# A change to a kernel

A Trainium2 kernel in Tile for eight cores. Each change is traced through the code before it is run; then its result is given, and at the end why.

## The inputs

From the reference program:

~~~python
D_MODEL = 2048
BATCH = 1
SEQ = 256
DEPTH = 1
ATTN_HEADS = 8
HEAD_DIM = 128
ATTN_WIDTH = ATTN_HEADS * HEAD_DIM
CONV_WIDTH = D_MODEL // 2
CONV_K = 3
MOBA_BLOCK = 256
MOBA_TOP_K = 3
QUERY_CHUNK = 64
D_FF = 4 * D_MODEL
PLE_DIM = 256
RMS_EPS = 1e-6
IN_SIZES = (ATTN_WIDTH, ATTN_WIDTH, ATTN_WIDTH, CONV_WIDTH, CONV_WIDTH, CONV_WIDTH, D_MODEL, D_MODEL)
IN_COLS = sum(IN_SIZES)
kernel_name = 'hybrid_moba_shortconv_block'
_drawn_inputs = setup_float32
def setup_float32(seed: int = 0) -> dict:
    key = jax.random.key(0)
    ks = jax.random.split(key, 16)
    f32 = jnp.float32
    def nrm(k, shape, scale):
        return jax.random.normal(k, shape, f32) * scale
    def gain(k, shape):
        return 1.0 + 0.05 * jax.random.normal(k, shape, f32)
    return {
        'x': nrm(ks[0], (BATCH, SEQ, D_MODEL), 1.0),
        'p': nrm(ks[1], (DEPTH, BATCH, SEQ, PLE_DIM), 1.0),
        'g_mix': gain(ks[2], (DEPTH, D_MODEL)),
        'w_in': nrm(ks[3], (DEPTH, D_MODEL, IN_COLS), D_MODEL ** -0.5),
        'g_q': gain(ks[4], (DEPTH, HEAD_DIM)),
        'g_k': gain(ks[5], (DEPTH, HEAD_DIM)),
        'w_conv': nrm(ks[6], (DEPTH, CONV_K, CONV_WIDTH), CONV_K ** -0.5),
        'w_attn_out': nrm(ks[7], (DEPTH, ATTN_WIDTH, D_MODEL), ATTN_WIDTH ** -0.5),
        'w_conv_out': nrm(ks[8], (DEPTH, CONV_WIDTH, D_MODEL), CONV_WIDTH ** -0.5),
        'w_o': nrm(ks[9], (DEPTH, D_MODEL, D_MODEL), D_MODEL ** -0.5),
        'g_mlp': gain(ks[10], (DEPTH, D_MODEL)),
        'w_up': nrm(ks[11], (DEPTH, D_MODEL, D_FF), D_MODEL ** -0.5),
        'w_down': nrm(ks[12], (DEPTH, D_FF, D_MODEL), D_FF ** -0.5),
        'g_ple': gain(ks[13], (DEPTH, D_MODEL)),
        'w_ple_gate': nrm(ks[14], (DEPTH, D_MODEL, D_MODEL), D_MODEL ** -0.5),
        'w_ple_proj': nrm(ks[15], (DEPTH, PLE_DIM, D_MODEL), PLE_DIM ** -0.5),
    }
def setup_float32(seed=0):
    import zlib
    import numpy as np
    out = dict(_drawn_inputs(seed))
    spreads = {}
    factors = {'g_q': 8.0, 'g_k': 8.0, 'g_ple': 23.076}
    for name, (base, spread) in spreads.items():
        noise = np.random.default_rng([zlib.crc32(name.encode()), seed]).standard_normal(out[name].shape)
        drawn = base * np.exp(spread * noise) if base else spread * noise
        out[name] = __import__('jax').numpy.asarray(drawn.astype(out[name].dtype))
    for name, factor in factors.items():
        out[name] = (out[name] * factor).astype(out[name].dtype)
    return out
def setup_inputs():
    return {k: jnp.asarray(v).astype(jnp.bfloat16) for k, v in setup_float32(0).items()}
~~~

## The kernel

This version passes the check below.

~~~python
import concourse.bass as bass
from concourse import mybir
BF = mybir.dt.bfloat16
F32 = mybir.dt.float32
ALU = mybir.AluOpType
ACTF = mybir.ActivationFunctionType
AX = mybir.AxisListType
G = [list(range(8))]
A8 = ("core_a", "core_b", "hbm")
EPS = 1e-6
NEG = -1e30
def input_shard_spec():
    return {
        "w_attn_out": (None, None, A8),
        "w_conv_out": (None, None, A8),
        "w_o": (None, None, A8),
        "w_up": (None, None, A8),
        "w_down": (None, A8, None),
        "w_ple_gate": (None, None, A8),
        "w_ple_proj": (None, None, A8),
        "w_conv": (None, None, A8),
        "g_mlp": (None, A8),
        "g_ple": (None, A8),
    }
def kernel(tc, ins, outs):
    nc = tc.nc
    out = outs[0]
    pid = nc.sync.partition_id()
    pid_a = nc.scalar.partition_id()
    V, S, P, T = nc.vector, nc.scalar, nc.gpsimd, nc.tensor
    SYNC = mybir.DependencyInfo(mybir.DependencyClass.Sync, mybir.DependencyReason.DATA)
    with tc.sbuf_pool(name="w", bufs=1) as wp, tc.sbuf_pool(name="ar", bufs=1) as ar, tc.sbuf_pool(name="sb", bufs=1) as sb, tc.psum_pool(name="ps", bufs=6) as ps, tc.psum_pool(name="pt", bufs=2) as pt:
        uid = [0]
        def tl(shape, dt=F32, pool=sb, tag=None):
            uid[0] += 1
            kw = {"tag": tag} if tag else {}
            return pool.tile(shape, dt, name=f"t{uid[0]}", **kw)
        def at_(off, shape, dt=F32):
            uid[0] += 1
            return ar.tile(shape, dt, name=f"a{uid[0]}", offset=off)
        def mmp(shape, dt=F32):
            uid[0] += 1
            return ps.tile(shape, dt, name=f"m{uid[0]}", tag="mm")
        def smp(shape, dt=F32):
            uid[0] += 1
            return pt.tile(shape, dt, name=f"s{uid[0]}", tag="sm")
        idf = tl([128, 128])
        P.memset(idf[:], 0.0)
        P.affine_select(out=idf[:], in_=idf[:], compare_op=ALU.not_equal, fill=1.0, base=0, pattern=[[-1, 128]], channel_multiplier=1)
        idb = tl([128, 128], BF)
        P.tensor_copy(out=idb[:], in_=idf[:])
        mask = tl([128, 384])
        P.memset(mask[:], 0.0)
        for o in (0, 256):
            P.affine_select(out=mask[:, o:o + 128], in_=mask[:, o:o + 128], compare_op=ALU.is_ge, fill=NEG, base=0, pattern=[[-1, 128]], channel_multiplier=1)
        inv128 = tl([128, 128], BF)
        P.memset(inv128[:], 1.0 / 128)
        epsc = tl([128, 1])
        P.memset(epsc[:], EPS)
        mhalf = tl([128, 2])
        P.memset(mhalf[:], -0.5)
        onec = tl([128, 2], BF)
        P.memset(onec[:], 1.0)
        loads = []
        def load(dst, src, gated=True, eng=None):
            d = (eng or nc.sync).dma_start(out=dst, in_=src)
            if gated:
                if len(loads) >= 2:
                    tc.add_manual_dep(d.ins, loads[-2].ins.name, SYNC, reason="pace")
                loads.append(d)
            return d
        xt = at_(40 * 1024, [128, 2, 2048], BF)
        xv = ins["x"][0].rearrange("(t p) c -> p t c", p=128)
        for q in range(4):
            load(xt[:, :, 512 * q:512 * q + 512], xv[:, :, 512 * q:512 * q + 512], gated=False)
        gr = tl([32, 128], BF)
        P.memset(gr[:], 0.0)
        load(gr[0:16, :], ins["g_mix"][0].rearrange("(k p) -> k p", p=128), False, S)
        load(gr[16:18, :], ins["g_mlp"][0].rearrange("(k p) -> k p", p=128), False, S)
        load(gr[18:20, :], ins["g_ple"][0].rearrange("(k p) -> k p", p=128), False, S)
        load(gr[20:21, :], ins["g_q"][:, :], False, S)
        load(gr[21:22, :], ins["g_k"][:, :], False, S)
        load(gr[22:25, :], ins["w_conv"][0], False, S)
        wz = {}
        def load_z(nm, base, off, w):
            wz[nm] = at_(off * 1024, [128, 16, w], BF)
            load(wz[nm][:], ins["w_in"][0, :, bass.ds(pid * w + base, w)].rearrange("(k p) c -> p k c", p=128))
        for i, nm in enumerate(("q", "k", "v")):
            load_z(nm, 1024 * i, 4 * i, 128)
        xo = tl([128, 2, 256], BF)
        load(xo[:], ins["x"][0, :, bass.ds(pid_a * 256, 256)].rearrange("(t p) c -> p t c", p=128), False, S)
        pn = tl([128, 2, 256], BF)
        load(pn[:], ins["p"][0, 0].rearrange("(t p) c -> p t c", p=128), False, S)
        wpp = tl([128, 2, 256], BF, wp)
        load(wpp[:], ins["w_ple_proj"][0].rearrange("(k p) c -> p k c", p=128), False, S)
        for nm, i in (("cc", 4), ("cx", 5), ("cb", 3)):
            load_z(nm, 1024 * i, 4 * i, 128)
        load_z("ga", 6144, 24, 256)
        load_z("gc", 8192, 32, 256)
        wao = tl([128, 8, 256], BF, wp)
        load(wao[:], ins["w_attn_out"][0].rearrange("(k p) c -> p k c", p=128))
        wco = tl([128, 8, 256], BF, wp)
        load(wco[:], ins["w_conv_out"][0].rearrange("(k p) c -> p k c", p=128))
        wo = tl([128, 16, 256], BF, wp)
        load(wo[:], ins["w_o"][0].rearrange("(k p) c -> p k c", p=128))
        wup = []
        for i in range(8):
            w = tl([128, 2, 1024], BF, wp)
            load(w[:], ins["w_up"][0, 256 * i:256 * i + 256, :].rearrange("(k p) c -> p k c", p=128))
            wup.append(w)
        wdn = []
        for i in range(8):
            w = tl([128, 2048], BF, wp) if i < 6 else at_((32 + 4 * (i - 6)) * 1024, [128, 2048], BF)
            load(w[:], ins["w_down"][0, 128 * i:128 * i + 128, :])
            wdn.append(w)
        wg = at_(24 * 1024, [128, 16, 256], BF)
        load(wg[:], ins["w_ple_gate"][0].rearrange("(k p) c -> p k c", p=128))
        gps = smp([128, 32], BF)
        T.transpose(gps[:], gr[:], idb[0:32, 0:32])
        gT = tl([128, 32])
        V.tensor_copy(out=gT[:], in_=gps[:])
        gqs = tl([128, 1])
        V.tensor_scalar(out=gqs[:], in0=gT[:, 20:21], scalar1=128.0 ** -0.5, scalar2=None, op0=ALU.mult)
        hT = at_(48 * 1024, [128, 16, 256], BF)
        ssx = tl([128, 2, 4])
        junk = tl([128, 512], BF)
        for q in range(4):
            tp = mmp([128, 4, 256], BF)
            for k in range(4):
                for t in range(2):
                    T.transpose(tp[:, k, 128 * t:128 * t + 128], xt[:, t, 512 * q + 128 * k:512 * q + 128 * k + 128], idb[:])
            V.tensor_tensor(out=hT[:, 4 * q:4 * q + 4, :], in0=tp[:], in1=gT[:, 4 * q:4 * q + 4].unsqueeze(2).to_broadcast([128, 4, 256]), op=ALU.mult)
            for t in range(2):
                S.activation(out=junk[:], in_=xt[:, t, 512 * q:512 * q + 512], func=ACTF.Square, accum_out=ssx[:, t, q:q + 1])
        ms = tl([128, 2])
        V.tensor_reduce(out=ms[:], in_=ssx[:], axis=AX.X, op=ALU.add)
        V.tensor_scalar(out=ms[:], in0=ms[:], scalar1=1.0 / 2048, scalar2=EPS, op0=ALU.mult, op1=ALU.add)
        rstd = tl([128, 2])
        P.tensor_tensor(out=rstd[:], in0=ms[:], in1=mhalf[:], op=ALU.pow)
        def bcast_rows(dst, col):
            rep = tl([128, 128], tag="rep")
            V.tensor_copy(out=rep[:], in_=col.to_broadcast([128, 128]))
            bp = smp([128, 128])
            T.matmul(bp[:], rep[:], idf[:], start=True, stop=True)
            V.tensor_copy(out=dst, in_=bp[:])
        rbc = tl([128, 256])
        for t in range(2):
            bcast_rows(rbc[:, 128 * t:128 * t + 128], rstd[:, t:t + 1])
        rbc2 = tl([128, 256])
        V.tensor_tensor(out=rbc2[:], in0=rbc[:], in1=rbc[:], op=ALU.mult)
        def zmm(nm, c0=0, t0=0, tn=256, dst=None):
            p_ = dst if dst is not None else mmp([128, tn])[:]
            for k in range(16):
                T.matmul(p_, wz[nm][:, k, c0:c0 + 128], hT[:, k, t0:t0 + tn], start=(k == 0), stop=(k == 15))
            return p_
        qk = at_(40 * 1024, [128, 2, 256])
        V.tensor_tensor(out=qk[:, 0, :], in0=zmm("q"), in1=rbc[:], op=ALU.mult)
        V.tensor_tensor(out=qk[:, 1, :], in0=zmm("k"), in1=rbc[:], op=ALU.mult)
        sqk = at_(42 * 1024, [128, 2, 256], BF)
        S.activation(out=sqk[:], in_=qk[:], func=ACTF.Square)
        vp = mmp([128, 2, 128])
        for t in range(2):
            for k in range(16):
                T.matmul(vp[:, t, :], hT[:, k, 128 * t:128 * t + 128], wz["v"][:, k, :], start=(k == 0), stop=(k == 15))
        vn = tl([128, 2, 128], BF)
        for t in range(2):
            S.activation(out=vn[:, t, :], in_=vp[:, t, :], func=ACTF.Copy, scale=rstd[:, t:t + 1])
        msp = mmp([128, 512])
        T.matmul(msp[:], inv128[:], sqk[:].rearrange("p a b -> p (a b)"), start=True, stop=True)
        rqk = at_(43 * 1024, [128, 2, 256])
        S.activation(out=rqk[:].rearrange("p a b -> p (a b)"), in_=msp[:], func=ACTF.Ln, bias=epsc[:])
        S.activation(out=rqk[:], in_=rqk[:], func=ACTF.Exp, scale=-0.5)
        qkn = at_(45 * 1024, [128, 2, 256])
        V.scalar_tensor_tensor(out=qkn[:, 0, :], in0=qk[:, 0, :], scalar=gqs[:], in1=rqk[:, 0, :], op0=ALU.mult, op1=ALU.mult)
        V.scalar_tensor_tensor(out=qkn[:, 1, :], in0=qk[:, 1, :], scalar=gT[:, 21:22], in1=rqk[:, 1, :], op0=ALU.mult, op1=ALU.mult)
        cc_p = zmm("cc")
        scp = mmp([128, 384])
        T.matmul(scp[:, 0:128], qkn[:, 0, 0:128], qkn[:, 1, 0:128], start=True, stop=True)
        T.matmul(scp[:, 128:384], qkn[:, 0, 128:256], qkn[:, 1, :], start=True, stop=True)
        sm = at_(0, [128, 384])
        V.tensor_tensor(out=sm[:], in0=scp[:], in1=mask[:], op=ALU.add)
        nm_ = tl([128, 2])
        V.tensor_reduce(out=nm_[:, 0:1], in_=sm[:, 0:128], axis=AX.X, op=ALU.max, negate=True)
        V.tensor_reduce(out=nm_[:, 1:2], in_=sm[:, 128:384], axis=AX.X, op=ALU.max, negate=True)
        pr = at_(1536, [128, 384])
        lsum = tl([128, 2])
        S.activation(out=pr[:, 0:128], in_=sm[:, 0:128], func=ACTF.Exp, bias=nm_[:, 0:1], accum_out=lsum[:, 0:1])
        S.activation(out=pr[:, 128:384], in_=sm[:, 128:384], func=ACTF.Exp, bias=nm_[:, 1:2], accum_out=lsum[:, 1:2])
        cx_p = zmm("cx")
        rl = tl([128, 2])
        V.reciprocal(out=rl[:], in_=lsum[:])
        pb = at_(3072, [128, 384], BF)
        V.tensor_scalar(out=pb[:, 0:128], in0=pr[:, 0:128], scalar1=rl[:, 0:1], scalar2=None, op0=ALU.mult)
        V.tensor_scalar(out=pb[:, 128:384], in0=pr[:, 128:384], scalar1=rl[:, 1:2], scalar2=None, op0=ALU.mult)
        ptp = mmp([128, 3, 128], BF)
        for i in range(3):
            T.transpose(ptp[:, i, :], pb[:, 128 * i:128 * i + 128], idb[:])
        pT = at_(3072 + 768, [128, 3, 128], BF)
        V.tensor_copy(out=pT[:], in_=ptp[:])
        ov = mmp([128, 256])
        T.matmul(ov[:, 0:128], vn[:, 0, :], pT[:, 0, :], start=True, stop=True)
        T.matmul(ov[:, 128:256], vn[:, 0, :], pT[:, 1, :], start=True, stop=False)
        T.matmul(ov[:, 128:256], vn[:, 1, :], pT[:, 2, :], start=False, stop=True)
        at = tl([128, 256], BF)
        S.activation(out=at[:], in_=ov[:], func=ACTF.Copy)
        r1a = tl([128, 8, 256], BF)
        r1c = tl([128, 8, 256], BF)
        r2 = [tl([128, 8, 256], BF) for _ in range(2)]
        r3 = [tl([128, 8, 256], BF) for _ in range(2)]
        r3s = [tl([128, 8, 1]) for _ in range(2)]
        r4 = [[tl([128, 8, 128], BF) for _ in range(2)] for _ in range(2)]
        r5 = [[tl([128, 8, 128], BF) for _ in range(2)] for _ in range(2)]
        r5s = [tl([128, 8, 1]) for _ in range(2)]
        r6 = [tl([128, 8, 256], BF) for _ in range(2)]
        shared = [r1a, r1c, *r2, *r3, *r3s, *r4[0], *r4[1], *r5[0], *r5[1], *r5s, *r6]
        with tc.collective(replica_groups=G, shared_outs=[b[:] for b in shared], sems=len(shared)) as cx:
            slot = {id(b): s for b, s in zip(shared, cx.sems)}
            def gather(dst, src):
                inc = cx.remote_dma_broadcast_einops(dst[:], src, remote_sem=slot[id(dst)], repeat="R p f -> S p R f")
                cx.wait_inc(slot[id(dst)], inc, acquire=[dst[:]])
            def a2a(dst, src):
                inc = cx.remote_dma_broadcast_einops(dst[:], src, remote_sem=slot[id(dst)], rearrange="R p S f -> S p R f")
                cx.wait_inc(slot[id(dst)], inc, acquire=[dst[:]])
            gather(r1a, at[:])
            cb_p = zmm("cb")
            ca = at_(5 * 1024, [128, 256])
            V.tensor_tensor(out=ca[:], in0=cc_p, in1=rbc2[:], op=ALU.mult)
            u = at_(6 * 1024, [128, 258])
            P.memset(u[:, 0:2], 0.0)
            V.tensor_tensor(out=u[:, 2:258], in0=cx_p, in1=ca[:], op=ALU.mult)
            cy = at_(8 * 1024, [128, 256])
            V.tensor_scalar(out=cy[:], in0=u[:, 0:256], scalar1=gT[:, 22:23], scalar2=None, op0=ALU.mult)
            V.scalar_tensor_tensor(out=cy[:], in0=u[:, 1:257], scalar=gT[:, 23:24], in1=cy[:], op0=ALU.mult, op1=ALU.add)
            V.scalar_tensor_tensor(out=cy[:], in0=u[:, 2:258], scalar=gT[:, 24:25], in1=cy[:], op0=ALU.mult, op1=ALU.add)
            cbs = at_(9 * 1024, [128, 256])
            V.tensor_tensor(out=cbs[:], in0=cb_p, in1=rbc[:], op=ALU.mult)
            cv = tl([128, 256], BF)
            V.tensor_tensor(out=cv[:], in0=cbs[:], in1=cy[:], op=ALU.mult)
            gather(r1c, cv[:])
            xop = smp([128, 2, 256], BF)
            for j in range(2):
                for t in range(2):
                    T.transpose(xop[:, j, 128 * t:128 * t + 128], xo[:, t, 128 * j:128 * j + 128], idb[:])
            xoT = tl([128, 2, 256])
            V.tensor_copy(out=xoT[:], in_=xop[:])
            pTp = smp([128, 2, 256], BF)
            for j in range(2):
                for t in range(2):
                    T.transpose(pTp[:, j, 128 * t:128 * t + 128], pn[:, t, 128 * j:128 * j + 128], idb[:])
            pTs = tl([128, 2, 256], BF)
            V.tensor_copy(out=pTs[:], in_=pTp[:])
            pph = tl([128, 2, 256])
            for t in range(2):
                pp = smp([128, 256])
                for k in range(2):
                    T.matmul(pp[:], pTs[:, k, 128 * t:128 * t + 128], wpp[:, k, :], start=(k == 0), stop=(k == 1))
                S.activation(out=pph[:, t, :], in_=pp[:], func=ACTF.Copy, scale=0.5)
            ta = at_(12 * 1024, [128, 2, 256])
            tg = {"ga": ta, "gc": at_(14 * 1024, [128, 2, 256])}
            def gates(h):
                hs = slice(128 * h, 128 * h + 128)
                for nm in ("ga", "gc"):
                    gp = mmp([128, 2, 128])
                    for j in range(2):
                        zmm(nm, 128 * j, 128 * h, 128, gp[:, j, :])
                    gz = tl([128, 2, 128], tag="gz")
                    V.tensor_tensor(out=gz[:], in0=gp[:], in1=rbc[:, hs].unsqueeze(1).to_broadcast([128, 2, 128]), op=ALU.mult)
                    S.activation(out=tg[nm][:, :, hs], in_=gz[:], func=ACTF.Tanh, scale=0.5)
            def outproj(h):
                hs = slice(128 * h, 128 * h + 128)
                parts = []
                for w, r, nm in ((wao, r1a, "ga"), (wco, r1c, "gc")):
                    yp = mmp([128, 2, 128])
                    for j in range(2):
                        for k in range(8):
                            T.matmul(yp[:, j, :], w[:, k, 128 * j:128 * j + 128], r[:, k, hs], start=(k == 0), stop=(k == 7))
                    m = tl([128, 2, 128], tag="m" + nm)
                    V.scalar_tensor_tensor(out=m[:], in0=tg[nm][:, :, hs], scalar=1.0, in1=yp[:], op0=ALU.add, op1=ALU.mult)
                    parts.append(m)
                mg = tl([128, 2, 128], BF)
                V.tensor_tensor(out=mg[:], in0=parts[0][:], in1=parts[1][:], op=ALU.add)
                gather(r2[h], mg[:].rearrange("p a b -> p (a b)"))
            r1T = at_(20 * 1024, [128, 2, 256])
            r1g = at_(22 * 1024, [128, 2, 256])
            def oproj(h):
                hs = slice(128 * h, 128 * h + 128)
                rp = mmp([128, 2, 128])
                for j in range(2):
                    for k in range(16):
                        T.matmul(rp[:, j, :], wo[:, k, 128 * j:128 * j + 128], r2[h][:, k // 2, 128 * (k % 2):128 * (k % 2) + 128], start=(k == 0), stop=(k == 15))
                V.scalar_tensor_tensor(out=r1T[:, :, hs], in0=rp[:], scalar=0.5, in1=xoT[:, :, hs], op0=ALU.mult, op1=ALU.add)
                h2 = tl([128, 2, 128], BF)
                V.tensor_tensor(out=h2[:], in0=r1T[:, :, hs], in1=gT[:, 16:18].unsqueeze(2).to_broadcast([128, 2, 128]), op=ALU.mult)
                gather(r3[h], h2[:].rearrange("p a b -> p (a b)"))
                V.tensor_tensor(out=r1g[:, :, hs], in0=r1T[:, :, hs], in1=gT[:, 18:20].unsqueeze(2).to_broadcast([128, 2, 128]), op=ALU.mult)
                sq = tl([128, 2, 128], BF, tag="sq")
                S.activation(out=sq[:], in_=r1T[:, :, hs], func=ACTF.Square)
                sp = smp([128, 1])
                for j in range(2):
                    T.matmul(sp[:], sq[:, j, :], onec[:, 0:1], start=(j == 0), stop=(j == 1))
                ss = tl([128, 1])
                V.tensor_copy(out=ss[:], in_=sp[:])
                gather(r3s[h], ss[:])
            uT = [at_((16 + 2 * i) * 1024, [128, 8, 128], BF) for i in range(2)]
            r1bc = [tl([128, 128]) for _ in range(2)]
            def rms1(h):
                s_ = tl([128, 1], tag="s1")
                V.tensor_reduce(out=s_[:], in_=r3s[h][:].rearrange("p a b -> p (a b)"), axis=AX.X, op=ALU.add)
                V.tensor_scalar(out=s_[:], in0=s_[:], scalar1=1.0 / 2048, scalar2=EPS, op0=ALU.mult, op1=ALU.add)
                i_ = tl([128, 1], tag="s2")
                V.reciprocal(out=i_[:], in_=s_[:])
                bcast_rows(r1bc[h][:], i_[:, 0:1])
            def up(h):
                for f in range(8):
                    p_ = mmp([128, 128])
                    for k in range(16):
                        T.matmul(p_[:], wup[k // 2][:, k % 2, 128 * f:128 * f + 128], r3[h][:, k // 2, 128 * (k % 2):128 * (k % 2) + 128], start=(k == 0), stop=(k == 15))
                    V.tensor_scalar(out=uT[h][:, f, :], in0=p_[:], scalar1=0.0, scalar2=None, op0=ALU.max)
                    V.tensor_tensor(out=uT[h][:, f, :], in0=uT[h][:, f, :], in1=uT[h][:, f, :], op=ALU.mult)
            def down(h):
                for j in range(2):
                    sd = at_((48 + 4 * h + 2 * j) * 1024, [128, 8, 128], BF)
                    for g in range(2):
                        p_ = mmp([128, 4, 128])
                        for i in range(4):
                            c = 2 * (4 * g + i) + j
                            for f in range(8):
                                T.matmul(p_[:, i, :], wdn[f][:, 128 * c:128 * c + 128], uT[h][:, f, :], start=(f == 0), stop=(f == 7))
                        V.tensor_tensor(out=sd[:, 4 * g:4 * g + 4, :], in0=p_[:], in1=r1bc[h][:].unsqueeze(1).to_broadcast([128, 4, 128]), op=ALU.mult)
                    a2a(r4[h][j], sd[:])
            q0 = [tl([128, 256]) for _ in range(2)]
            r2T = tl([128, 2, 256])
            def reduce2(h):
                hs = slice(128 * h, 128 * h + 128)
                sp = smp([128, 1])
                qp = mmp([128, 256])
                for j in range(2):
                    ap_ = mmp([128, 128])
                    for r in range(8):
                        T.matmul(ap_[:], idb[:], r4[h][j][:, r, :], start=(r == 0), stop=(r == 7))
                    h3 = tl([128, 128], BF)
                    V.scalar_tensor_tensor(out=h3[:], in0=ap_[:], scalar=gT[:, 18 + j:19 + j], in1=r1g[:, j, hs], op0=ALU.mult, op1=ALU.add)
                    gather(r5[h][j], h3[:])
                    V.tensor_tensor(out=r2T[:, j, hs], in0=ap_[:], in1=r1T[:, j, hs], op=ALU.add)
                    sq = tl([128, 128], BF, tag="sq2")
                    S.activation(out=sq[:], in_=r2T[:, j, hs], func=ACTF.Square)
                    T.matmul(sp[:], sq[:], onec[:, 0:1], start=(j == 0), stop=(j == 1))
                ss = tl([128, 1])
                V.tensor_copy(out=ss[:], in_=sp[:])
                gather(r5s[h], ss[:])
                for j in range(2):
                    T.transpose(qp[:, 128 * j:128 * j + 128], r2T[:, j, hs], idf[:])
                V.tensor_tensor(out=q0[h][:], in0=qp[:], in1=pph[:, h, :], op=ALU.add)
            def gate(h):
                gp = mmp([128, 256])
                for j in range(2):
                    for r in range(8):
                        T.matmul(gp[:], r5[h][j][:, r, :], wg[:, 2 * r + j, :], start=(j == 0 and r == 0), stop=(j == 1 and r == 7))
                s_ = tl([128, 1], tag="s1")
                V.tensor_reduce(out=s_[:], in_=r5s[h][:].rearrange("p a b -> p (a b)"), axis=AX.X, op=ALU.add)
                V.tensor_scalar(out=s_[:], in0=s_[:], scalar1=4.0 / 2048, scalar2=4 * EPS, op0=ALU.mult, op1=ALU.add)
                i_ = tl([128, 1], tag="s2")
                P.tensor_tensor(out=i_[:], in0=s_[:], in1=mhalf[:, 0:1], op=ALU.pow)
                t_ = tl([128, 256], tag="gt")
                S.activation(out=t_[:], in_=gp[:], func=ACTF.Tanh, scale=i_[:, 0:1])
                V.tensor_tensor(out=t_[:], in0=t_[:], in1=pph[:, h, :], op=ALU.mult)
                o_ = tl([128, 256], BF)
                V.tensor_tensor(out=o_[:], in0=t_[:], in1=q0[h][:], op=ALU.add)
                gather(r6[h], o_[:])
                nc.sync.dma_start(out=out[0, 128 * h:128 * h + 128, :], in_=r6[h][:].rearrange("p a b -> p (a b)"))
            gates(0)
            outproj(0)
            gates(1)
            oproj(0)
            outproj(1)
            rms1(0)
            up(0)
            oproj(1)
            rms1(1)
            down(0)
            up(1)
            reduce2(0)
            gate(0)
            down(1)
            reduce2(1)
            gate(1)
~~~

## The check

Each version is built for the chip and then run in the instruction-level simulator with its race detector on. The run must end, and the outputs must be finite and agree with the reference within bounds. A version can fail by a data race, a semaphore race, a deadlock, NaN or inf, wrong values, a read of memory that it has not written, or a refusal by the build. The simulator fills memory that was never written with NaN and refuses most reads of bytes that still belong to an earlier tile. Tile gives a tile its slot at its first write; tiles of one tag take their slots in the order in which the code first writes them, while other ready work may be reordered; a deadlock over slots is found when the kernel is built. The race detector takes semaphore waits and drains, with what follows from them, as order. Queue order serves between TensorE's matmuls and transposes, except in the row-tile case below; on another engine it does not order a compute instruction's write after an earlier compute instruction's read, whatever the distance. It also counts as data races, when nothing orders them, two engines on one PSUM bank and 32-partition quadrant, reads included; two matmuls from different row tiles of one tiling mode into one bank and quadrant; and two Pool instructions in which different Q7 cores both read or both write the same 16 partitions, the cores being counted from each operand's start partition. A wait on an engine's compute instruction covers its earlier compute instructions. Most reads of SBUF or PSUM bytes last written under another tensor's name are refused, padding included.

## Change 1, to the kernel above

~~~diff
--- before.py
+++ after.py
@@ -9,6 +9,7 @@
 A8 = ("core_a", "core_b", "hbm")
 EPS = 1e-6
 NEG = -1e30
+DEPTH = 3
 def input_shard_spec():
     return {
         "w_attn_out": (None, None, A8),
@@ -18,7 +19,6 @@
         "w_down": (None, A8, None),
         "w_ple_gate": (None, None, A8),
         "w_ple_proj": (None, None, A8),
-        "w_conv": (None, None, A8),
         "g_mlp": (None, A8),
         "g_ple": (None, A8),
     }
@@ -44,80 +44,85 @@
         def smp(shape, dt=F32):
             uid[0] += 1
             return pt.tile(shape, dt, name=f"s{uid[0]}", tag="sm")
+        half = (pid_a // 2) * 256
+        gr = tl([28, 128], BF)
+        S.dma_start(out=gr[0:16, :], in_=ins["g_mix"][0].rearrange("(k p) -> k p", p=128))
+        S.dma_start(out=gr[16:18, :], in_=ins["g_mlp"][0].rearrange("(k p) -> k p", p=128))
+        S.dma_start(out=gr[18:20, :], in_=ins["g_ple"][0].rearrange("(k p) -> k p", p=128))
+        S.dma_start(out=gr[20:21, :], in_=ins["g_q"][:, :])
+        S.dma_start(out=gr[21:22, :], in_=ins["g_k"][:, :])
+        for j in range(2):
+            S.dma_start(out=gr[22 + 3 * j:25 + 3 * j, :], in_=ins["w_conv"][0, :, bass.ds(half + 128 * j, 128)])
+        loads = []
+        def load(dst, src, eng=None):
+            d = nc.sync.dma_start(out=dst, in_=src)
+            if len(loads) >= DEPTH:
+                tc.add_manual_dep(d.ins, loads[-DEPTH].ins.name, SYNC, reason="pace")
+            loads.append(d)
+            return d
+        xt = at_(40 * 1024, [128, 2, 2048], BF)
+        xv = ins["x"][0].rearrange("(t p) c -> p t c", p=128)
+        for q in range(4):
+            nc.sync.dma_start(out=xt[:, :, 512 * q:512 * q + 512], in_=xv[:, :, 512 * q:512 * q + 512])
         idf = tl([128, 128])
         P.memset(idf[:], 0.0)
         P.affine_select(out=idf[:], in_=idf[:], compare_op=ALU.not_equal, fill=1.0, base=0, pattern=[[-1, 128]], channel_multiplier=1)
         idb = tl([128, 128], BF)
         P.tensor_copy(out=idb[:], in_=idf[:])
-        mask = tl([128, 384])
+        epsc = tl([128, 1])
+        P.memset(epsc[:], EPS)
+        mhalf = tl([128, 1])
+        P.memset(mhalf[:], -0.5)
+        mask = tl([128, 256])
         P.memset(mask[:], 0.0)
-        for o in (0, 256):
-            P.affine_select(out=mask[:, o:o + 128], in_=mask[:, o:o + 128], compare_op=ALU.is_ge, fill=NEG, base=0, pattern=[[-1, 128]], channel_multiplier=1)
+        P.affine_select(out=mask[:, 128:256], in_=mask[:, 128:256], compare_op=ALU.is_ge, fill=NEG, base=0, pattern=[[-1, 128]], channel_multiplier=1)
         inv128 = tl([128, 128], BF)
         P.memset(inv128[:], 1.0 / 128)
-        epsc = tl([128, 1])
-        P.memset(epsc[:], EPS)
-        mhalf = tl([128, 2])
-        P.memset(mhalf[:], -0.5)
         onec = tl([128, 2], BF)
         P.memset(onec[:], 1.0)
-        loads = []
-        def load(dst, src, gated=True, eng=None):
-            d = (eng or nc.sync).dma_start(out=dst, in_=src)
-            if gated:
-                if len(loads) >= 2:
-                    tc.add_manual_dep(d.ins, loads[-2].ins.name, SYNC, reason="pace")
-                loads.append(d)
-            return d
-        xt = at_(40 * 1024, [128, 2, 2048], BF)
-        xv = ins["x"][0].rearrange("(t p) c -> p t c", p=128)
-        for q in range(4):
-            load(xt[:, :, 512 * q:512 * q + 512], xv[:, :, 512 * q:512 * q + 512], gated=False)
-        gr = tl([32, 128], BF)
-        P.memset(gr[:], 0.0)
-        load(gr[0:16, :], ins["g_mix"][0].rearrange("(k p) -> k p", p=128), False, S)
-        load(gr[16:18, :], ins["g_mlp"][0].rearrange("(k p) -> k p", p=128), False, S)
-        load(gr[18:20, :], ins["g_ple"][0].rearrange("(k p) -> k p", p=128), False, S)
-        load(gr[20:21, :], ins["g_q"][:, :], False, S)
-        load(gr[21:22, :], ins["g_k"][:, :], False, S)
-        load(gr[22:25, :], ins["w_conv"][0], False, S)
         wz = {}
-        def load_z(nm, base, off, w):
-            wz[nm] = at_(off * 1024, [128, 16, w], BF)
-            load(wz[nm][:], ins["w_in"][0, :, bass.ds(pid * w + base, w)].rearrange("(k p) c -> p k c", p=128))
-        for i, nm in enumerate(("q", "k", "v")):
-            load_z(nm, 1024 * i, 4 * i, 128)
+        seg0 = (pid % 2) * 3072 + (pid // 2) * 256
+        def load_z(nm, base, off, n=2):
+            wz[nm] = at_(off * 1024, [128, 16, 256], BF)
+            sv = ins["w_in"][0, :, bass.ds(base, 256)].rearrange("(k p) c -> p k c", p=128)
+            m = 16 // n
+            for i in range(n):
+                load(wz[nm][:, m * i:m * i + m, :], sv[:, m * i:m * i + m, :])
+        load_z("s1", seg0 + 1024, 8, 4)
+        load_z("s0", seg0, 0)
+        load_z("s2", seg0 + 2048, 16)
+        load_z("ga", pid * 256 + 6144, 24)
+        load_z("gc", pid * 256 + 8192, 32)
         xo = tl([128, 2, 256], BF)
-        load(xo[:], ins["x"][0, :, bass.ds(pid_a * 256, 256)].rearrange("(t p) c -> p t c", p=128), False, S)
-        pn = tl([128, 2, 256], BF)
-        load(pn[:], ins["p"][0, 0].rearrange("(t p) c -> p t c", p=128), False, S)
-        wpp = tl([128, 2, 256], BF, wp)
-        load(wpp[:], ins["w_ple_proj"][0].rearrange("(k p) c -> p k c", p=128), False, S)
-        for nm, i in (("cc", 4), ("cx", 5), ("cb", 3)):
-            load_z(nm, 1024 * i, 4 * i, 128)
-        load_z("ga", 6144, 24, 256)
-        load_z("gc", 8192, 32, 256)
+        load(xo[:], ins["x"][0, :, bass.ds(pid * 256, 256)].rearrange("(t p) c -> p t c", p=128))
         wao = tl([128, 8, 256], BF, wp)
         load(wao[:], ins["w_attn_out"][0].rearrange("(k p) c -> p k c", p=128))
         wco = tl([128, 8, 256], BF, wp)
         load(wco[:], ins["w_conv_out"][0].rearrange("(k p) c -> p k c", p=128))
         wo = tl([128, 16, 256], BF, wp)
-        load(wo[:], ins["w_o"][0].rearrange("(k p) c -> p k c", p=128))
+        for i in range(2):
+            load(wo[:, 8 * i:8 * i + 8, :], ins["w_o"][0, 1024 * i:1024 * i + 1024, :].rearrange("(k p) c -> p k c", p=128))
+        pn = tl([128, 2, 256], BF)
+        load(pn[:], ins["p"][0, 0].rearrange("(t p) c -> p t c", p=128))
+        wpp = tl([128, 2, 256], BF, wp)
+        load(wpp[:], ins["w_ple_proj"][0].rearrange("(k p) c -> p k c", p=128))
         wup = []
-        for i in range(8):
-            w = tl([128, 2, 1024], BF, wp)
-            load(w[:], ins["w_up"][0, 256 * i:256 * i + 256, :].rearrange("(k p) c -> p k c", p=128))
+        for i in range(4):
+            w = tl([128, 16, 256], BF, wp) if i < 3 else at_(56 * 1024, [128, 16, 256], BF)
+            for q in range(2):
+                load(w[:, 8 * q:8 * q + 8, :], ins["w_up"][0, 1024 * q:1024 * q + 1024, 256 * i:256 * i + 256].rearrange("(k p) c -> p k c", p=128))
             wup.append(w)
         wdn = []
         for i in range(8):
-            w = tl([128, 2048], BF, wp) if i < 6 else at_((32 + 4 * (i - 6)) * 1024, [128, 2048], BF)
+            w = tl([128, 2048], BF, wp) if i < 3 else at_((0, 4, 32, 36, 64)[i - 3] * 1024, [128, 2048], BF)
             load(w[:], ins["w_down"][0, 128 * i:128 * i + 128, :])
             wdn.append(w)
         wg = at_(24 * 1024, [128, 16, 256], BF)
-        load(wg[:], ins["w_ple_gate"][0].rearrange("(k p) c -> p k c", p=128))
-        gps = smp([128, 32], BF)
-        T.transpose(gps[:], gr[:], idb[0:32, 0:32])
-        gT = tl([128, 32])
+        for i in range(2):
+            load(wg[:, 8 * i:8 * i + 8, :], ins["w_ple_gate"][0, 1024 * i:1024 * i + 1024, :].rearrange("(k p) c -> p k c", p=128))
+        gps = smp([128, 28], BF)
+        T.transpose(gps[:], gr[:], idb[0:28, 0:28])
+        gT = tl([128, 28])
         V.tensor_copy(out=gT[:], in_=gps[:])
         gqs = tl([128, 1])
         V.tensor_scalar(out=gqs[:], in0=gT[:, 20:21], scalar1=128.0 ** -0.5, scalar2=None, op0=ALU.mult)
@@ -134,77 +139,53 @@
                 S.activation(out=junk[:], in_=xt[:, t, 512 * q:512 * q + 512], func=ACTF.Square, accum_out=ssx[:, t, q:q + 1])
         ms = tl([128, 2])
         V.tensor_reduce(out=ms[:], in_=ssx[:], axis=AX.X, op=ALU.add)
-        V.tensor_scalar(out=ms[:], in0=ms[:], scalar1=1.0 / 2048, scalar2=EPS, op0=ALU.mult, op1=ALU.add)
         rstd = tl([128, 2])
-        P.tensor_tensor(out=rstd[:], in0=ms[:], in1=mhalf[:], op=ALU.pow)
+        S.activation(out=rstd[:], in_=ms[:], func=ACTF.Ln, scale=1.0 / 2048, bias=epsc[:])
+        S.activation(out=rstd[:], in_=rstd[:], func=ACTF.Exp, scale=-0.5)
         def bcast_rows(dst, col):
             rep = tl([128, 128], tag="rep")
             V.tensor_copy(out=rep[:], in_=col.to_broadcast([128, 128]))
             bp = smp([128, 128])
             T.matmul(bp[:], rep[:], idf[:], start=True, stop=True)
             V.tensor_copy(out=dst, in_=bp[:])
+        def zseg(nm, n=2):
+            p_ = mmp([128, 2, 256])
+            m = 16 // n
+            for q in range(n):
+                for j in range(2):
+                    for k in range(m * q, m * q + m):
+                        T.matmul(p_[:, j, :], wz[nm][:, k, 128 * j:128 * j + 128], hT[:, k, :], start=(k == 0), stop=(k == 15))
+            return p_
+        z1 = zseg("s1", 4)
         rbc = tl([128, 256])
         for t in range(2):
             bcast_rows(rbc[:, 128 * t:128 * t + 128], rstd[:, t:t + 1])
-        rbc2 = tl([128, 256])
-        V.tensor_tensor(out=rbc2[:], in0=rbc[:], in1=rbc[:], op=ALU.mult)
-        def zmm(nm, c0=0, t0=0, tn=256, dst=None):
-            p_ = dst if dst is not None else mmp([128, tn])[:]
-            for k in range(16):
-                T.matmul(p_, wz[nm][:, k, c0:c0 + 128], hT[:, k, t0:t0 + tn], start=(k == 0), stop=(k == 15))
-            return p_
-        qk = at_(40 * 1024, [128, 2, 256])
-        V.tensor_tensor(out=qk[:, 0, :], in0=zmm("q"), in1=rbc[:], op=ALU.mult)
-        V.tensor_tensor(out=qk[:, 1, :], in0=zmm("k"), in1=rbc[:], op=ALU.mult)
-        sqk = at_(42 * 1024, [128, 2, 256], BF)
-        S.activation(out=sqk[:], in_=qk[:], func=ACTF.Square)
-        vp = mmp([128, 2, 128])
+        rbb = rbc[:].unsqueeze(1).to_broadcast([128, 2, 256])
+        def norm(zp, gain, off):
+            raw = at_(off, [128, 2, 256])
+            V.tensor_tensor(out=raw[:], in0=zp[:], in1=rbb, op=ALU.mult)
+            sq = at_(off + 2048, [128, 2, 256], BF)
+            S.activation(out=sq[:], in_=raw[:], func=ACTF.Square)
+            mp = mmp([128, 512])
+            T.matmul(mp[:], inv128[:], sq[:].rearrange("p a b -> p (a b)"), start=True, stop=True)
+            rn = at_(off + 3072, [128, 2, 256])
+            rnf = rn[:].rearrange("p a b -> p (a b)")
+            S.activation(out=rnf, in_=mp[:], func=ACTF.Ln, bias=epsc[:])
+            S.activation(out=rnf, in_=rnf, func=ACTF.Exp, scale=-0.5)
+            nn = at_(off + 5120, [128, 2, 256])
+            V.scalar_tensor_tensor(out=nn[:], in0=raw[:], scalar=gain, in1=rn[:], op0=ALU.mult, op1=ALU.mult)
+            return raw, nn
+        z0 = zseg("s0")
+        ccs, kn = norm(z1, gT[:, 21:22], 56 * 1024)
+        vp = mmp([128, 2, 256])
         for t in range(2):
             for k in range(16):
-                T.matmul(vp[:, t, :], hT[:, k, 128 * t:128 * t + 128], wz["v"][:, k, :], start=(k == 0), stop=(k == 15))
-        vn = tl([128, 2, 128], BF)
+                T.matmul(vp[:, t, :], hT[:, k, 128 * t:128 * t + 128], wz["s2"][:, k, :], start=(k == 0), stop=(k == 15))
+        cbs, qn = norm(z0, gqs[:], 64 * 1024)
+        vn = tl([128, 2, 256], BF)
         for t in range(2):
             S.activation(out=vn[:, t, :], in_=vp[:, t, :], func=ACTF.Copy, scale=rstd[:, t:t + 1])
-        msp = mmp([128, 512])
-        T.matmul(msp[:], inv128[:], sqk[:].rearrange("p a b -> p (a b)"), start=True, stop=True)
-        rqk = at_(43 * 1024, [128, 2, 256])
-        S.activation(out=rqk[:].rearrange("p a b -> p (a b)"), in_=msp[:], func=ACTF.Ln, bias=epsc[:])
-        S.activation(out=rqk[:], in_=rqk[:], func=ACTF.Exp, scale=-0.5)
-        qkn = at_(45 * 1024, [128, 2, 256])
-        V.scalar_tensor_tensor(out=qkn[:, 0, :], in0=qk[:, 0, :], scalar=gqs[:], in1=rqk[:, 0, :], op0=ALU.mult, op1=ALU.mult)
-        V.scalar_tensor_tensor(out=qkn[:, 1, :], in0=qk[:, 1, :], scalar=gT[:, 21:22], in1=rqk[:, 1, :], op0=ALU.mult, op1=ALU.mult)
-        cc_p = zmm("cc")
-        scp = mmp([128, 384])
-        T.matmul(scp[:, 0:128], qkn[:, 0, 0:128], qkn[:, 1, 0:128], start=True, stop=True)
-        T.matmul(scp[:, 128:384], qkn[:, 0, 128:256], qkn[:, 1, :], start=True, stop=True)
-        sm = at_(0, [128, 384])
-        V.tensor_tensor(out=sm[:], in0=scp[:], in1=mask[:], op=ALU.add)
-        nm_ = tl([128, 2])
-        V.tensor_reduce(out=nm_[:, 0:1], in_=sm[:, 0:128], axis=AX.X, op=ALU.max, negate=True)
-        V.tensor_reduce(out=nm_[:, 1:2], in_=sm[:, 128:384], axis=AX.X, op=ALU.max, negate=True)
-        pr = at_(1536, [128, 384])
-        lsum = tl([128, 2])
-        S.activation(out=pr[:, 0:128], in_=sm[:, 0:128], func=ACTF.Exp, bias=nm_[:, 0:1], accum_out=lsum[:, 0:1])
-        S.activation(out=pr[:, 128:384], in_=sm[:, 128:384], func=ACTF.Exp, bias=nm_[:, 1:2], accum_out=lsum[:, 1:2])
-        cx_p = zmm("cx")
-        rl = tl([128, 2])
-        V.reciprocal(out=rl[:], in_=lsum[:])
-        pb = at_(3072, [128, 384], BF)
-        V.tensor_scalar(out=pb[:, 0:128], in0=pr[:, 0:128], scalar1=rl[:, 0:1], scalar2=None, op0=ALU.mult)
-        V.tensor_scalar(out=pb[:, 128:384], in0=pr[:, 128:384], scalar1=rl[:, 1:2], scalar2=None, op0=ALU.mult)
-        ptp = mmp([128, 3, 128], BF)
-        for i in range(3):
-            T.transpose(ptp[:, i, :], pb[:, 128 * i:128 * i + 128], idb[:])
-        pT = at_(3072 + 768, [128, 3, 128], BF)
-        V.tensor_copy(out=pT[:], in_=ptp[:])
-        ov = mmp([128, 256])
-        T.matmul(ov[:, 0:128], vn[:, 0, :], pT[:, 0, :], start=True, stop=True)
-        T.matmul(ov[:, 128:256], vn[:, 0, :], pT[:, 1, :], start=True, stop=False)
-        T.matmul(ov[:, 128:256], vn[:, 1, :], pT[:, 2, :], start=False, stop=True)
-        at = tl([128, 256], BF)
-        S.activation(out=at[:], in_=ov[:], func=ACTF.Copy)
-        r1a = tl([128, 8, 256], BF)
-        r1c = tl([128, 8, 256], BF)
+        r1 = [tl([128, 8, 256], BF) for _ in range(2)]
         r2 = [tl([128, 8, 256], BF) for _ in range(2)]
         r3 = [tl([128, 8, 256], BF) for _ in range(2)]
         r3s = [tl([128, 8, 1]) for _ in range(2)]
@@ -212,7 +193,7 @@
         r5 = [[tl([128, 8, 128], BF) for _ in range(2)] for _ in range(2)]
         r5s = [tl([128, 8, 1]) for _ in range(2)]
         r6 = [tl([128, 8, 256], BF) for _ in range(2)]
-        shared = [r1a, r1c, *r2, *r3, *r3s, *r4[0], *r4[1], *r5[0], *r5[1], *r5s, *r6]
+        shared = [*r1, *r2, *r3, *r3s, *r4[0], *r4[1], *r5[0], *r5[1], *r5s, *r6]
         with tc.collective(replica_groups=G, shared_outs=[b[:] for b in shared], sems=len(shared)) as cx:
             slot = {id(b): s for b, s in zip(shared, cx.sems)}
             def gather(dst, src):
@@ -221,22 +202,58 @@
             def a2a(dst, src):
                 inc = cx.remote_dma_broadcast_einops(dst[:], src, remote_sem=slot[id(dst)], rearrange="R p S f -> S p R f")
                 cx.wait_inc(slot[id(dst)], inc, acquire=[dst[:]])
-            gather(r1a, at[:])
-            cb_p = zmm("cb")
-            ca = at_(5 * 1024, [128, 256])
-            V.tensor_tensor(out=ca[:], in0=cc_p, in1=rbc2[:], op=ALU.mult)
-            u = at_(6 * 1024, [128, 258])
-            P.memset(u[:, 0:2], 0.0)
-            V.tensor_tensor(out=u[:, 2:258], in0=cx_p, in1=ca[:], op=ALU.mult)
-            cy = at_(8 * 1024, [128, 256])
-            V.tensor_scalar(out=cy[:], in0=u[:, 0:256], scalar1=gT[:, 22:23], scalar2=None, op0=ALU.mult)
-            V.scalar_tensor_tensor(out=cy[:], in0=u[:, 1:257], scalar=gT[:, 23:24], in1=cy[:], op0=ALU.mult, op1=ALU.add)
-            V.scalar_tensor_tensor(out=cy[:], in0=u[:, 2:258], scalar=gT[:, 24:25], in1=cy[:], op0=ALU.mult, op1=ALU.add)
-            cbs = at_(9 * 1024, [128, 256])
-            V.tensor_tensor(out=cbs[:], in0=cb_p, in1=rbc[:], op=ALU.mult)
-            cv = tl([128, 256], BF)
-            V.tensor_tensor(out=cv[:], in0=cbs[:], in1=cy[:], op=ALU.mult)
-            gather(r1c, cv[:])
+            cand = [tl([128, 2, 256], BF) for _ in range(2)]
+            xTp = smp([128, 2, 256], BF)
+            for j in range(2):
+                for t in range(2):
+                    T.transpose(xTp[:, j, 128 * t:128 * t + 128], vn[:, t, 128 * j:128 * j + 128], idb[:])
+            u = at_(0, [128, 2, 258])
+            P.memset(u[:, :, 0:2], 0.0)
+            cy = at_(2560, [128, 2, 256])
+            def conv():
+                V.tensor_tensor(out=u[:, :, 2:258], in0=xTp[:], in1=ccs[:], op=ALU.mult)
+                for j in range(2):
+                    V.tensor_scalar(out=cy[:, j], in0=u[:, j, 0:256], scalar1=gT[:, 22 + 3 * j:23 + 3 * j], scalar2=None, op0=ALU.mult)
+                    for i in (1, 2):
+                        V.scalar_tensor_tensor(out=cy[:, j], in0=u[:, j, i:i + 256], scalar=gT[:, 22 + 3 * j + i:23 + 3 * j + i], in1=cy[:, j], op0=ALU.mult, op1=ALU.add)
+                for h in range(2):
+                    hs = slice(128 * h, 128 * h + 128)
+                    V.tensor_tensor(out=cand[h][:, 1].rearrange("p (a b) -> p a b", a=2), in0=cbs[:, :, hs], in1=cy[:, :, hs], op=ALU.mult)
+            par = nc.vector.partition_id() % 2
+            def attend(h):
+                nk = 128 * (h + 1)
+                sp = mmp([128, 2, nk])
+                for j in range(2):
+                    T.matmul(sp[:, j, :], qn[:, j, 128 * h:128 * h + 128], kn[:, j, 0:nk], start=True, stop=True)
+                sm = at_(8192 + 1024 * h, [128, 2, nk])
+                V.tensor_tensor(out=sm[:], in0=sp[:], in1=mask[:, 256 - nk:256].unsqueeze(1).to_broadcast([128, 2, nk]), op=ALU.add)
+                nm_ = tl([128, 2])
+                V.tensor_reduce(out=nm_[:], in_=sm[:], axis=AX.X, op=ALU.max, negate=True)
+                ls = tl([128, 2])
+                for j in range(2):
+                    S.activation(out=sm[:, j, :], in_=sm[:, j, :], func=ACTF.Exp, bias=nm_[:, j:j + 1], accum_out=ls[:, j:j + 1])
+                rl = tl([128, 2])
+                V.reciprocal(out=rl[:], in_=ls[:])
+                pb = at_(6144 + 512 * h, [128, 2, nk], BF)
+                for j in range(2):
+                    V.tensor_scalar(out=pb[:, j, :], in0=sm[:, j, :], scalar1=rl[:, j:j + 1], scalar2=None, op0=ALU.mult)
+                tp = mmp([128, 2, nk], BF)
+                for j in range(2):
+                    for i in range(h + 1):
+                        T.transpose(tp[:, j, 128 * i:128 * i + 128], pb[:, j, 128 * i:128 * i + 128], idb[:])
+                pT = at_(4608 + 512 * h, [128, 2, nk], BF)
+                V.tensor_copy(out=pT[:], in_=tp[:])
+                ov = mmp([128, 256])
+                for j in range(2):
+                    for i in range(h + 1):
+                        T.matmul(ov[:, 128 * j:128 * j + 128], vn[:, i, 128 * j:128 * j + 128], pT[:, j, 128 * i:128 * i + 128], start=(i == 0), stop=(i == h))
+                S.activation(out=cand[h][:, 0], in_=ov[:], func=ACTF.Copy)
+                pay = tl([128, 256], BF)
+                V.tensor_copy(out=pay[:], in_=cand[h][:, bass.ds(par, 1)].rearrange("p a b -> p (a b)"))
+                gather(r1[h], pay[:])
+            attend(0)
+            conv()
+            attend(1)
             xop = smp([128, 2, 256], BF)
             for j in range(2):
                 for t in range(2):
@@ -262,18 +279,19 @@
                 for nm in ("ga", "gc"):
                     gp = mmp([128, 2, 128])
                     for j in range(2):
-                        zmm(nm, 128 * j, 128 * h, 128, gp[:, j, :])
+                        for k in range(16):
+                            T.matmul(gp[:, j, :], wz[nm][:, k, 128 * j:128 * j + 128], hT[:, k, hs], start=(k == 0), stop=(k == 15))
                     gz = tl([128, 2, 128], tag="gz")
                     V.tensor_tensor(out=gz[:], in0=gp[:], in1=rbc[:, hs].unsqueeze(1).to_broadcast([128, 2, 128]), op=ALU.mult)
                     S.activation(out=tg[nm][:, :, hs], in_=gz[:], func=ACTF.Tanh, scale=0.5)
             def outproj(h):
                 hs = slice(128 * h, 128 * h + 128)
                 parts = []
-                for w, r, nm in ((wao, r1a, "ga"), (wco, r1c, "gc")):
+                for i, (w, nm) in enumerate(((wao, "ga"), (wco, "gc"))):
                     yp = mmp([128, 2, 128])
                     for j in range(2):
                         for k in range(8):
-                            T.matmul(yp[:, j, :], w[:, k, 128 * j:128 * j + 128], r[:, k, hs], start=(k == 0), stop=(k == 7))
+                            T.matmul(yp[:, j, :], w[:, k, 128 * j:128 * j + 128], r1[h][:, 2 * (k // 2) + i, 128 * (k % 2):128 * (k % 2) + 128], start=(k == 0), stop=(k == 7))
                     m = tl([128, 2, 128], tag="m" + nm)
                     V.scalar_tensor_tensor(out=m[:], in0=tg[nm][:, :, hs], scalar=1.0, in1=yp[:], op0=ALU.add, op1=ALU.mult)
                     parts.append(m)
@@ -310,26 +328,39 @@
                 i_ = tl([128, 1], tag="s2")
                 V.reciprocal(out=i_[:], in_=s_[:])
                 bcast_rows(r1bc[h][:], i_[:, 0:1])
-            def up(h):
+            def up(h, f):
+                p_ = mmp([128, 128])
+                for k in range(16):
+                    T.matmul(p_[:], wup[f // 2][:, k, 128 * (f % 2):128 * (f % 2) + 128], r3[h][:, k // 2, 128 * (k % 2):128 * (k % 2) + 128], start=(k == 0), stop=(k == 15))
+                rl = tl([128, 128], tag="relu%d" % (f % 2))
+                S.activation(out=rl[:], in_=p_[:], func=ACTF.Relu)
+                V.tensor_tensor(out=uT[h][:, f, :], in0=rl[:], in1=rl[:], op=ALU.mult)
+            def scale_a2a(h, j, tiles):
+                sd = at_((48 + 4 * h + 2 * j) * 1024, [128, 8, 128], BF)
+                for g in range(2):
+                    V.tensor_tensor(out=sd[:, 4 * g:4 * g + 4, :], in0=tiles[g][:], in1=r1bc[h][:].unsqueeze(1).to_broadcast([128, 4, 128]), op=ALU.mult)
+                a2a(r4[h][j], sd[:])
+            def down0():
+                ts = [[mmp([128, 4, 128]) for _ in range(2)] for _ in range(2)]
                 for f in range(8):
-                    p_ = mmp([128, 128])
-                    for k in range(16):
-                        T.matmul(p_[:], wup[k // 2][:, k % 2, 128 * f:128 * f + 128], r3[h][:, k // 2, 128 * (k % 2):128 * (k % 2) + 128], start=(k == 0), stop=(k == 15))
-                    V.tensor_scalar(out=uT[h][:, f, :], in0=p_[:], scalar1=0.0, scalar2=None, op0=ALU.max)
-                    V.tensor_tensor(out=uT[h][:, f, :], in0=uT[h][:, f, :], in1=uT[h][:, f, :], op=ALU.mult)
-            def down(h):
-                for j in range(2):
-                    sd = at_((48 + 4 * h + 2 * j) * 1024, [128, 8, 128], BF)
+                    for j in range(2):
+                        for g in range(2):
+                            for i in range(4):
+                                c = 2 * (4 * g + i) + j
+                                T.matmul(ts[j][g][:, i, :], wdn[f][:, 128 * c:128 * c + 128], uT[0][:, f, :], start=(f == 0), stop=(f == 7))
+                for j in range(2):
+                    scale_a2a(0, j, ts[j])
+            def down1():
+                for j in range(2):
+                    ts = [mmp([128, 4, 128]) for _ in range(2)]
                     for g in range(2):
-                        p_ = mmp([128, 4, 128])
                         for i in range(4):
                             c = 2 * (4 * g + i) + j
                             for f in range(8):
-                                T.matmul(p_[:, i, :], wdn[f][:, 128 * c:128 * c + 128], uT[h][:, f, :], start=(f == 0), stop=(f == 7))
-                        V.tensor_tensor(out=sd[:, 4 * g:4 * g + 4, :], in0=p_[:], in1=r1bc[h][:].unsqueeze(1).to_broadcast([128, 4, 128]), op=ALU.mult)
-                    a2a(r4[h][j], sd[:])
-            q0 = [tl([128, 256]) for _ in range(2)]
-            r2T = tl([128, 2, 256])
+                                T.matmul(ts[g][:, i, :], wdn[f][:, 128 * c:128 * c + 128], uT[1][:, f, :], start=(f == 0), stop=(f == 7))
+                    scale_a2a(1, j, ts)
+            q0 = [at_((10 + i) * 1024, [128, 256]) for i in range(2)]
+            r2T = at_(8 * 1024, [128, 2, 256])
             def reduce2(h):
                 hs = slice(128 * h, 128 * h + 128)
                 sp = smp([128, 1])
@@ -370,17 +401,19 @@
                 nc.sync.dma_start(out=out[0, 128 * h:128 * h + 128, :], in_=r6[h][:].rearrange("p a b -> p (a b)"))
             gates(0)
             outproj(0)
+            oproj(0)
             gates(1)
-            oproj(0)
             outproj(1)
+            oproj(1)
             rms1(0)
-            up(0)
-            oproj(1)
             rms1(1)
-            down(0)
-            up(1)
+            for c in range(4):
+                for h in range(2):
+                    for f in (2 * c, 2 * c + 1):
+                        up(h, f)
+            down0()
             reduce2(0)
             gate(0)
-            down(1)
+            down1()
             reduce2(1)
             gate(1)
~~~

### Trace

1. The diff, hunk by hunk.
 - `w_conv` loses its shard. `gr` becomes [28,128], filled on the ScalarE queue from `half`.
 - Loads are paced by `DEPTH = 3`. `mask` is [128,256], `mhalf` is [128,1].
 - `wz` holds `s0`, `s1`, `s2` at 0, 8 and 16 KiB, plus `ga` and `gc`. `wup[3]` sits at 56 KiB; `wdn[3..7]` at 0, 4, 32, 36, 64 KiB.
 - `rstd` moves to Ln and Exp. `zseg` interleaves two column groups in one PSUM bank. `norm` works at 56 and 64 KiB.
 - `r1a`, `r1c` become `r1[0]`, `r1[1]`. `cand`, `conv`, `attend` and `par` are new.
 - `outproj` reads `r1[h]` by even and odd rank. `up` takes `f`; `down0` and `down1` replace `down`; `q0` and `r2T` move into `ar`. The call order changes.

2. `gr`. Are all 28 rows written before the transpose? Rows 0:16, 16:18, 18:20, 20, 21, then 22:25 and 25:28: that is 28, so the removed memset is not needed. `half + 128*j` at core 7 is 768 + 128 = 896, ending at 1024 = `CONV_WIDTH`, and the full array is now present. The identity is `idb[0:28, 0:28]`, matching. Closed.

3. Segment addresses. Core 0: `seg0` = 0, so s0/s1/s2 = q/k/v heads 0 and 1. Core 1: 3072, 4096, 5120 = cb/cc/cx, channels 0 to 255. Core 7: 3072 + 768 = 3840, and s2 ends at 5888 + 256 = 6144, before `ga`. Core pair i therefore handles the 256 columns from 256·i. `outproj` reads rank `2*(k//2)+i`, columns 128·(k%2), which matches. Closed.

4. `ar` extents. `norm` covers 7 KiB: 56 to 63 and 64 to 71 KiB. `u` is 2·258·4 = 2064 bytes, below 2560. `cy` ends at 4608; pT spans 4608–5120 and 5120–6144; pb 6144–6656 and 6656–7680; sm 8192–9216 and 9216–11264. Nothing overlaps live among these.
 `wup[3]` at 56 KiB and `wdn[3]` at 0 are loaded in code before `norm` and `u` take the same bytes. Could the load take the place first, so that `norm` waits for a tile only released after `up`? These tiles bear distinct names, a slot goes at the first write, and ready work may be reordered. The `wup[3]` load is paced behind some nine MiB of earlier loads, while `norm` follows the first segment. The lines do not fix which goes first; a slot deadlock stays possible and not shown.

5. `zseg("s1", 4)`. The tile [128,2,256] fp32 is 2048 bytes per partition: one bank. Trip q=0: j=0 runs k=0..3 with `start` at k=0; then j=1 runs k=0 with `start=(k == 0)`. Does that second start touch j=0's columns? The Trainium skill's PSUM page says `first_mm` clears the written bits of the whole 2 KiB bank on the quadrants written, not only of its output columns. So j=0's bits are clear. Trip q=1, j=0, k=4 has no start: the bit is clear and the product overwrites, losing k=0..3. From k=5 it adds. Last trip: j=0 holds k=4..15 and j=1 holds k=0..15. `zseg("s0")` with n=2 loses k=0..7 of j=0. On a chip the values are finite and wrong.

6. `down0`. Order f, j, g, i; `ts[j][g]` is [128,4,128] fp32, one bank. At f=0 the starts for i=0,1,2,3 each clear the bank, so only i=3 keeps its bits. At f=1, i=0,1,2 overwrite. Three quarters of the columns lose f=0. `down1` finishes each i before the next and is sound. A second such fault.

7. `conv` and `attend`: who writes `cand`? `cand[h]` is [128,2,256] in `sb`, with no memset. Plane 0 is written in `attend(h)` by `S.activation(out=cand[h][:, 0], ...)`. Plane 1 is written only in `conv` by `V.tensor_tensor(out=cand[h][:, 1]...)`. The reader is `V.tensor_copy(out=pay[:], in_=cand[h][:, bass.ds(par, 1)]...)` inside `attend(h)`, with `par` the core's parity.

8. The calls are `attend(0)`, `conv()`, `attend(1)`. Core 0: par=0, plane 0 of `cand[0]` has just been written; good. Core 1: par=1, plane 1 of `cand[0]` is read, and its only writer is in `conv()`, coded afterwards. Could the scheduler hoist `conv`'s write before the read? The write follows the read in code, so dependency tracking keeps it as a write after read, and the read stays first. Could an earlier tile have left bytes there? `sb` tiles are not placed over others except by tag, and the two `cand` tiles have their own names. The bytes are unwritten, and bytes left under another name would be refused as well. For h=1, `conv()` precedes `attend(1)`, so plane 1 is written.

9. Consequence: on cores 1, 3, 5 and 7 the first `pay` reads never-written memory, which the simulator fills with NaN. This stands before every later use of the data.

10. Remaining places. `mask[:, 256 - nk:256]`: h=0 takes the causal half, h=1 zeros then causal; right. Vector operands of `conv` are `xTp` in PSUM and `ccs` in SBUF, one PSUM input, legal. `xTp` holds an `sm` slot until `conv`, and `attend` uses only `mm` tiles, so no slot cycle arises there. `mhalf[:, 0:1]` in `gate` fits [128,1]. In `up`, ScalarE writes the relu tile and VectorE squares it, both SBUF. The h=1 loads of `q0` and `r2T` at 8–12 KiB come after sm is done.

11. Weighing. On a chip steps 5 and 6 give finite errors. Step 8 is certain on every schedule on odd cores. Step 4's slot order could stop the build earlier, but the lines do not establish it. The forecast is a read of never-written memory at `pay` in `attend(0)`; a report as NaN is the nearest alternative.

Verdict before the run: it reads memory that it has not written, or goes out of bounds (chance of passing: 3 in 100).

### Result

The version deadlocked.

~~~text
concourse.bass_interp.DeadlockException: Deadlock detected!
Tile a53_346 (needed by I-347, InstTensorTensor from kernel.py::166) is waiting for a slot of tag 'offset=57344 bytes=2048 bufs=1 align_bytes=32' of pool 'ar' (bufs=1); live tiles on the bytes of that tag's free slots: a24_185.
Tile a88_434 (needed by I-435, InstMemset from kernel.py::211) is waiting for a slot of tag 'offset=0 bytes=2080 bufs=1 align_bytes=32' of pool 'ar' (bufs=1); live tiles on the bytes of that tag's free slots: a28_194.
Tile a30_198 (needed by I-199, InstDMACopy from kernel.py::58) is waiting for a slot of tag 'offset=32768 bytes=4096 bufs=1 align_bytes=32' of pool 'ar' (bufs=1); live tiles on the bytes of that tag's free slots: a14_160.
Tile a31_200 (needed by I-201, InstDMACopy from kernel.py::58) is waiting for a slot of tag 'offset=36864 bytes=4096 bufs=1 align_bytes=32' of pool 'ar' (bufs=1); live tiles on the bytes of that tag's free slots: a14_160.
Tile a59_390 (needed by I-391, InstTensorTensor from kernel.py::166) is waiting for a slot of tag 'offset=65536 bytes=2048 bufs=1 align_bytes=32' of pool 'ar' (bufs=1); live tiles on the bytes of that tag's free slots: a32_202.
If tiles on the same bytes must be live at the same time, give one of them other bytes, for example with offset= or a larger ring window.
Core 0, ins I-205, InstDMACopy from kernel.py::58 deadlocked waiting for instruction I-199, InstDMACopy from kernel.py::58 to complete in instruction I-205
Core 0, ins I-206, InstDMACopy from kernel.py::58 deadlocked waiting for instruction I-201, InstDMACopy from kernel.py::58 to complete in instruction I-206
Core 0, ins I-349, InstActivation from kernel.py::168 deadlocked waiting for instruction I-347, InstTensorTensor from kernel.py::166 to complete in instruction I-349
Core 0, ins I-351, InstMatmult from kernel.py::170 deadlocked waiting for instruction I-349, InstActivation from kernel.py::168 to complete in instruction I-351
[cut]
~~~

## Trying a fix

Step 4 found the overlap: at 57344 a53 waits for wup[3] (a24), at 0 u (a88) for wdn[3] (a28), at 65536 a59 for wdn[7] (a32). First writes keep code order, so those loads belong after attend(1). Steps 5, 6 and 8 name hidden faults, mended too.

~~~diff
--- before.py
+++ after.py
@@ -108,17 +108,11 @@
         load(wpp[:], ins["w_ple_proj"][0].rearrange("(k p) c -> p k c", p=128))
         wup = []
-        for i in range(4):
+        def load_up(i):
             w = tl([128, 16, 256], BF, wp) if i < 3 else at_(56 * 1024, [128, 16, 256], BF)
             for q in range(2):
                 load(w[:, 8 * q:8 * q + 8, :], ins["w_up"][0, 1024 * q:1024 * q + 1024, 256 * i:256 * i + 256].rearrange("(k p) c -> p k c", p=128))
             wup.append(w)
-        wdn = []
-        for i in range(8):
-            w = tl([128, 2048], BF, wp) if i < 3 else at_((0, 4, 32, 36, 64)[i - 3] * 1024, [128, 2048], BF)
-            load(w[:], ins["w_down"][0, 128 * i:128 * i + 128, :])
-            wdn.append(w)
-        wg = at_(24 * 1024, [128, 16, 256], BF)
-        for i in range(2):
-            load(wg[:, 8 * i:8 * i + 8, :], ins["w_ple_gate"][0, 1024 * i:1024 * i + 1024, :].rearrange("(k p) c -> p k c", p=128))
+        for i in range(3):
+            load_up(i)
         gps = smp([128, 28], BF)
         T.transpose(gps[:], gr[:], idb[0:28, 0:28])
@@ -152,6 +146,6 @@
             p_ = mmp([128, 2, 256])
             m = 16 // n
-            for q in range(n):
-                for j in range(2):
+            for j in range(2):
+                for q in range(n):
                     for k in range(m * q, m * q + m):
                         T.matmul(p_[:, j, :], wz[nm][:, k, 128 * j:128 * j + 128], hT[:, k, :], start=(k == 0), stop=(k == 15))
@@ -252,7 +246,16 @@
                 V.tensor_copy(out=pay[:], in_=cand[h][:, bass.ds(par, 1)].rearrange("p a b -> p (a b)"))
                 gather(r1[h], pay[:])
+            conv()
             attend(0)
-            conv()
             attend(1)
+            load_up(3)
+            wdn = []
+            for i in range(8):
+                w = tl([128, 2048], BF, wp) if i < 3 else at_((0, 4, 32, 36, 64)[i - 3] * 1024, [128, 2048], BF)
+                load(w[:], ins["w_down"][0, 128 * i:128 * i + 128, :])
+                wdn.append(w)
+            wg = at_(24 * 1024, [128, 16, 256], BF)
+            for i in range(2):
+                load(wg[:, 8 * i:8 * i + 8, :], ins["w_ple_gate"][0, 1024 * i:1024 * i + 1024, :].rearrange("(k p) c -> p k c", p=128))
             xop = smp([128, 2, 256], BF)
             for j in range(2):
@@ -343,9 +346,9 @@
             def down0():
                 ts = [[mmp([128, 4, 128]) for _ in range(2)] for _ in range(2)]
-                for f in range(8):
-                    for j in range(2):
-                        for g in range(2):
-                            for i in range(4):
-                                c = 2 * (4 * g + i) + j
+                for j in range(2):
+                    for g in range(2):
+                        for i in range(4):
+                            c = 2 * (4 * g + i) + j
+                            for f in range(8):
                                 T.matmul(ts[j][g][:, i, :], wdn[f][:, 128 * c:128 * c + 128], uT[0][:, f, :], start=(f == 0), stop=(f == 7))
                 for j in range(2):
~~~

The late weights now take bytes after norm, u, cy and the attention tiles in code, and their loads wait only for work that needs none of them. No byte is added. conv() before both attend calls fills plane 1 of cand. zseg and down0 finish one column group before starting the next in its bank. The remaining risks are pacing edges that cross into the collective block, and a further fault in the new attention or pairing code. Chance of passing: 72 in 100.

The patched version passed the check.

The pass confirms that the patched version, with all its hunks together, builds and gives right values in the simulator; it was not run on a chip. The patch cures the slot cycle. Step 4 had not "found" `wdn[7]`. The mends for steps 5, 6 and 8 were not tested alone. Given up: the interleaved groups of `zseg` and `down0`, `attend(0)` before `conv()`, and the early place in the code of the loads of `wup[3]`, `wdn` and `wg`. The patch moves more than the cycle needs: `wdn[0..2]`, `wdn[5]`, `wdn[6]` and `wg` share no bytes with `norm`, `conv` or `attend`, so the try's sentence on the late weights holds only for `wup[3]`, `wdn[3]`, `wdn[4]` and `wdn[7]`. Starting only each bank's first matmul and stopping only its last would be another mend.

## Why change 1 failed

Of tiles placed by offset that overlap, Tile keeps the first writes in code order, each waiting for the last use of the tiles written earlier on its bytes. Here that rule closes a cycle.

`wup[3]` is released only after `up` reads it. `up` needs `r3`, hence `r1`, hence `attend`, hence `kn` from the `norm` that waits for the bytes. `wdn[3]` and `wdn[7]` are likewise held for `down0` and `down1`, which need what `conv` and `attend` make.

In the original kernel late weights shared 24 to 40 KiB only with `ga` and `gc`, coded earlier, and no later tile used those bytes.

On a chip. The build stops while the instructions are being ordered, so no program exists and nothing reaches a chip.

The trace in hindsight. Step 4 asked the right question, then left it: "a slot deadlock stays possible and not shown." It counted the pacing of the `wup[3]` load as a reason that `norm` might come first. Overlapping placed tiles keep the code order of their first writes, and the load stands earlier. It also skipped `wdn[7]` at 64 KiB, over the second `norm`, and `wdn[4]` at 4 KiB, over `cy`, `pT` and `pb`, and said "nine MiB" where the earlier paced loads total about 10.4.

Step 11 allowed that the slot order could stop the build first, but wrongly said that the lines do not establish it, and so forecast the unwritten `cand` read. Step 10 called `q0` and `r2T` loads; they are computed tiles.

Steps 5, 6 and 8 named faults that no run showed, since the build stopped first.

To carry over. When a prefetch into a fixed offset is coded before a temporary on the same bytes, follow the prefetched tile to its last reader. If that reader depends on the temporary, pacing the load does not prevent a slot deadlock.
